# A change to a kernel

A Trainium2 kernel in raw Bass. Each change is traced through the code before it is run; then its result is given, and at the end why.

## The inputs

From the reference program:

~~~python
D_MODEL = 2048
BATCH = 1
SEQ = 256
DEPTH = 1
HEAD_DIM = 128
N_SB_HEADS = 8
N_NSA_HEADS = 8
N_NSA_KV = 2
NSA_GROUP = N_NSA_HEADS // N_NSA_KV
SB_WIDTH = N_SB_HEADS * HEAD_DIM
NSA_WIDTH = N_NSA_HEADS * HEAD_DIM
KV_WIDTH = N_NSA_KV * HEAD_DIM
MIX_WIDTH = SB_WIDTH + NSA_WIDTH
N_GATES = 3 * N_NSA_HEADS
IN_SPLITS = (SB_WIDTH, SB_WIDTH, SB_WIDTH, NSA_WIDTH, KV_WIDTH, KV_WIDTH, KV_WIDTH, KV_WIDTH, KV_WIDTH, KV_WIDTH, N_GATES)
IN_COLS = sum(IN_SPLITS)
Q_BLOCK = 128
CMP_BLOCK = 32
CMP_STRIDE = 16
CMP_HIDDEN = 256
SEL_BLOCK = 64
N_SELECT = 16
SEL_Q_CHUNK = 32
WINDOW = 512
N_BUCKETS = 32
MAX_DISTANCE = 128
PEER_HEADS = 8
PEER_N_KEYS = 128
PEER_N_EXPERTS = PEER_N_KEYS * PEER_N_KEYS
PEER_D_KEY = 256
PEER_TOPK = 16
PEER_TOKEN_CHUNK = 128
EPS = 1e-6
NEG = -1e30
BIG = 1e30
kernel_name = 'hybrid_sb_nsa_peer_layer'
_drawn_inputs = setup_inputs
def setup_inputs(seed: int = 0) -> dict:
    key = jax.random.key(seed)
    ks = jax.random.split(key, 19)
    f32 = jnp.float32
    L = DEPTH
    def nrm(k, shape, scale):
        return jax.random.normal(k, shape, f32) * scale
    def gain(k, shape):
        return 1.0 + 0.02 * jax.random.normal(k, shape, f32)
    return {
        'x': nrm(ks[0], (BATCH, SEQ, D_MODEL), 1.0),
        'norm1_g': gain(ks[1], (L, D_MODEL)),
        'w_in': nrm(ks[2], (L, D_MODEL, IN_COLS), D_MODEL ** -0.5),
        'cmp_pe': nrm(ks[3], (L, CMP_BLOCK, HEAD_DIM), 0.2),
        'cmp_k_w1': nrm(ks[4], (L, CMP_BLOCK * HEAD_DIM, CMP_HIDDEN), (CMP_BLOCK * HEAD_DIM) ** -0.5),
        'cmp_k_w2': nrm(ks[5], (L, CMP_HIDDEN, HEAD_DIM), CMP_HIDDEN ** -0.5),
        'cmp_v_w1': nrm(ks[6], (L, CMP_BLOCK * HEAD_DIM, CMP_HIDDEN), (CMP_BLOCK * HEAD_DIM) ** -0.5),
        'cmp_v_w2': nrm(ks[7], (L, CMP_HIDDEN, HEAD_DIM), CMP_HIDDEN ** -0.5),
        'q_norm_g': gain(ks[8], (L, HEAD_DIM)),
        'k_norm_g': gain(ks[9], (L, HEAD_DIM)),
        'rel_bias_table': nrm(ks[10], (N_BUCKETS, N_NSA_HEADS), 0.5),
        'sb_out_g': gain(ks[11], (L, SB_WIDTH)),
        'nsa_out_g': gain(ks[12], (L, NSA_WIDTH)),
        'w_out': nrm(ks[13], (L, MIX_WIDTH, D_MODEL), MIX_WIDTH ** -0.5),
        'norm2_g': gain(ks[14], (L, D_MODEL)),
        'peer_w_query': nrm(ks[15], (L, D_MODEL, PEER_HEADS * PEER_D_KEY), D_MODEL ** -0.5),
        'peer_sub_keys': nrm(ks[16], (L, PEER_HEADS, 2, PEER_N_KEYS, PEER_D_KEY // 2), (PEER_D_KEY // 2) ** -0.5),
        'peer_expert_u': nrm(ks[17], (L, PEER_N_EXPERTS, D_MODEL), D_MODEL ** -0.5),
        'peer_expert_v': nrm(ks[18], (L, PEER_N_EXPERTS, D_MODEL), 0.5),
    }
def setup_inputs(seed=0):
    import zlib
    import numpy as np
    out = dict(_drawn_inputs(seed))
    spreads = {}
    factors = {'q_norm_g': 3.388,
     'k_norm_g': 3.317,
     'sb_out_g': 28.928,
     'nsa_out_g': 29.453,
     'norm2_g': 16.037}
    for name, (base, spread) in spreads.items():
        noise = np.random.default_rng([zlib.crc32(name.encode()), seed]).standard_normal(out[name].shape)
        drawn = base * np.exp(spread * noise) if base else spread * noise
        out[name] = jnp.asarray(drawn.astype(out[name].dtype))
    for name, factor in factors.items():
        out[name] = (out[name] * factor).astype(out[name].dtype)
    return out
~~~

## The kernel

This version passes the check below. Parts that the changes do not touch are left out, as marked.

~~~python
from contextlib import ExitStack
import numpy as np
import concourse.bass as bass
from concourse import mybir
ALU = mybir.AluOpType
ACT = mybir.ActivationFunctionType
F32 = mybir.dt.float32
F32R = mybir.dt.float32r
U32 = mybir.dt.uint32
AX_X = mybir.AxisListType.X
P = 128
T = 256
D = 2048
TT = T // P
KC = D // P
HD = 128
NH = 8
NG = 2
GROUP = NH // NG
IN_COLS = 5656
EPS = 1e-6
NEG = -1e30
SCALE = HD ** -0.5
CMP_BLOCK, CMP_STRIDE, CMP_HIDDEN = 32, 16, 256
NC = (T - CMP_BLOCK) // CMP_STRIDE + 1
N_BUCKETS, MAX_DISTANCE = 32, 128
# ... lines 27 to 31 left out
COL_KCMP, COL_VCMP, COL_KSLC, COL_VSLC, COL_KWIN, COL_VWIN, COL_GATE = 4096, 4352, 4608, 4864, 5120, 5376, 5632
N_GATES = IN_COLS - COL_GATE
G_NORM1, G_NORM2, G_MIX, G_Q, G_K, G_PE = 0, 16, 32, 48, 49, 50
G_ALL = G_PE + CMP_BLOCK
RAW = 4
SPLIT = 2
STEP = 1024
CHUNK = 512
W_IN_CHUNKS = COL_GATE // CHUNK
STEPS_PER_CHUNK = D * CHUNK // P // STEP
TAIL_STEPS = 2
TAIL_K = KC // TAIL_STEPS
# ... lines 44 to 51 left out
RAW_IN = 0
RAW_CMP = RAW_IN + W_IN_CHUNKS * STEPS_PER_CHUNK
RAW_OUT = RAW_CMP + CMP_STEPS
RAW_QUERY = RAW_OUT + W_CHUNKS * STEPS_PER_CHUNK
RAW_U = RAW_QUERY + W_CHUNKS * STEPS_PER_CHUNK
RAW_V = RAW_U + E_STEPS
SP_IN = 0
SP_TAIL = SP_IN + W_IN_CHUNKS * STEPS_PER_CHUNK
SP_OUT = SP_TAIL + TAIL_STEPS
SP_QUERY = SP_OUT + W_CHUNKS * STEPS_PER_CHUNK
SP_U = SP_QUERY + W_CHUNKS * STEPS_PER_CHUNK
SP_V = SP_U + U_UNITS
# ... lines 64 to 69 stand in the diff
BUILD_STEPS = T // TOKENS_PER_BANK
HEADS = TT * NH
TILES_PER_HEAD = 4
ROUTE_TILES = HEADS * TILES_PER_HEAD
assert NE_T - ROUTE_TILES == BUILD_STEPS
HEAD_OPS = 28
# ... lines 76 to 82 left out
def layer(nc, x, norm1_g, w_in, cmp_pe, cmp_k_w1, cmp_k_w2, cmp_v_w1, cmp_v_w2, q_norm_g, k_norm_g,
          rel_bias_table, sb_out_g, nsa_out_g, w_out, norm2_g, peer_w_query, peer_sub_keys,
          peer_expert_u, peer_expert_v, onehot, out):
    with ExitStack() as ctx:
# ... lines 87 to 89 left out
        def sem(name):
            if name not in sems:
                sems[name] = ctx.enter_context(nc.semaphore(name))
            return sems[name]
# ... lines 94 to 96 left out
        raw = sb("raw", [P, RAW, STEP])
        split_hi = sb("split_hi", [P, SPLIT, STEP], F32R)
        split_lo = sb("split_lo", [P, SPLIT, STEP], F32R)
        ht = sb("ht", [P, KC, 2 * T], F32R)
        ident = sb("ident", [P, P])
# ... lines 102 to 109 left out
        ps = ctx.enter_context(nc.psum_tensor("ps", [P, 8, 512], F32))
        psf = ps[:, :, :].rearrange("p b n -> p (b n)")
# ... lines 112 to 121 left out
        nrstd = tiny(24)
# ... lines 123 to 141 left out
        PROJ = part(TT * IN_COLS).rearrange("p (t n) -> p t n", t=TT)
        MIX = part(TT * D).rearrange("p (t d) -> p t d", t=TT)
        A_XN = A_PROJ + TT * IN_COLS + TT * D
        XN = part(TT * D).rearrange("p (t d) -> p t d", t=TT)
        QKT = part(4 * 512, A_XN).rearrange("p (h n) -> p h n", h=4)
        T1f = part(4 * 384)
        T2f = part(4 * 384)
        T1 = T1f.rearrange("p (h n) -> p h n", h=4)
        T2 = T2f.rearrange("p (h n) -> p h n", h=4)
# ... lines 151 to 153 left out
        A_QT = at_big[0]
        QT = part(NH * T).rearrange("p (h n) -> p h n", h=NH)
        KT = part(2 * NG * T).rearrange("p (b g n) -> p b g n", b=2, g=NG)
        KVC = part(2 * NG * T).rearrange("p (b g n) -> p b g n", b=2, g=NG)
        W2S = part(512).rearrange("p (w n) -> p w n", w=4)
        neg_tri, neg_ones, before = part(P), part(P), part(P)
        cmp_p = KVC.rearrange("p b g n -> p (b g n)")[:, 0:16 * NC]
        SQ = big[:, A_QT:A_QT + 2048]
        SQK = big[:, A_QT + 2048:A_QT + 3072]
        gain_rows = MIX[:, 0, 1536:1536 + P]
        HG = big[:, A_XN:A_XN + 512].rearrange("p (v n) -> p v n", v=2)
# ... lines 165 to 168 left out
        BLK = PROJ[:, :, 0:CMP_BLOCK * 64].rearrange("p v (l n) -> p v l n", l=CMP_BLOCK)
        PCT = PROJ[:, 0, 0:2048].rearrange("p (b n) -> p b n", b=16)
        W_TAIL = MIX[:, 1, BIAS_W:BIAS_W + KC * N_GATES].rearrange("p (k n) -> p k n", k=KC)
        tail_raw = MIX[:, 1, BIAS_W:BIAS_W + KC * N_GATES]
        ROWB = MIX[0:NH, 0, 0:BIAS_W]
        TABLE = MIX[0:N_BUCKETS, 0, 1024:1024 + NH]
        ONEHOT = MIX[0:N_BUCKETS, 1, 0:BIAS_W]
# ... lines 176 to 180 left out
        S = part(4096).rearrange("p (t w n) -> p t w n", t=TT, w=HP)
# ... lines 182 to 208 left out
        hi_done, split_done, split_free = sem("hi_done"), sem("split_done"), sem("split_free")
        acc_free = sem("acc_free")
# ... lines 211 to 213 left out
        def loaded(eng, slot, g):
            eng.wait_ge(raw_loaded[slot], 16 * (g // RAW + 1))
        block = ctx.enter_context(nc.Block())
        @block.sync
        def _(sp):
# ... lines 219 to 232 left out
                sp.dma_start(gain_rows[row:row + n, :], src.rearrange("(a n) -> a n", n=P)).then_inc(sem("gains_loaded"), 16)
            sp.dma_start(gain_rows[G_PE:G_ALL, :], cmp_pe[0]).then_inc(sem("gains_loaded"), 16)
            sp.dma_start(TABLE, rel_bias_table).then_inc(sem("table_loaded"), 16)
            sp.dma_start(ONEHOT, onehot).then_inc(sem("table_loaded"), 16)
            sp.dma_start(W_TAIL, win_k[:, :, COL_GATE:IN_COLS]).then_inc(sem("tail_loaded"), 16)
# ... lines 238 to 242 left out
            for s in range(CMP_STEPS):
                if s < RAW:
                    sp.wait_ge(split_done, SP_TAIL - RAW + s + 1)
                else:
                    sp.wait_ge(cmp_used, s - RAW + 1)
# ... lines 248 to 250 left out
            for s in range(RAW):
                sp.wait_ge(cmp_used, CMP_STEPS - RAW + s + 1)
                load(s, wout_k[:, 2 * s:2 * s + 2, 0:CHUNK], (2, CHUNK))
            for s in range(RAW, STEPS_PER_CHUNK):
                sp.wait_ge(split_done, SP_OUT + s - RAW + 1)
# ... lines 256 to 263 left out
            for s in range(RAW):
                sp.wait_ge(split_done, SP_U + s - RAW + 1)
                load(s, u_rows[s // 2, s % 2])
            with sp.Fori(1, NE_T // 2) as pair:
                i = pair * 2
                for s in range(RAW):
                    sp.wait_ge(u_turned, i * 4 + 2 * (s - RAW + 1))
                    load(s, u_rows[bass.ds(i + s // 2, 1), s % 2].rearrange("a p d -> (a p) d"))
            for s in range(RAW):
                sp.wait_ge(u_turned, U_UNITS - 2 * (RAW - s - 1))
                load(s, v_rows[s // 2, s % 2])
            with sp.Fori(1, NE_T // 2) as pair:
                i = pair * 2
                for s in range(RAW):
                    sp.wait_ge(split_done, i * 2 + s - RAW + SP_V + 1)
# ... lines 279 to 287 left out
        def _(pool):
            made = sem("constants")
            pool.memset(ident[:], 0.0).then_inc(made, 1)
            pool.memset(neg_tri, -1.0).then_inc(made, 1)
            pool.memset(before, 1.0).then_inc(made, 1)
            pool.memset(neg_ones, -1.0).then_inc(made, 1)
# ... lines 294 to 305 left out
            def power(n, v):
                pool.wait_ge(sem("mean_square"), n)
                pool.tensor_tensor(v, v, minus_half[0:v.shape[0], 0:v.shape[1]], ALU.pow).then_inc(sem("inverse_rms"), 1)
            power(1, rstd[:, 0:TT])
            pool.wait_ge(sem("rows_turned"), 1)
            pool.memset(MIX[:, :, 1024:2048], 0.0).then_inc(sem("nsa_cleared"), 1)
            pool.wait_ge(sem("bias_rows"), 1)
# ... lines 313 to 322 stand in the diff
            pool.wait_ge(sem("picks_turned"), 1)
            pool.memset(WACT[:, ROUTE_TILES:NE_T, :], 1.0).then_inc(sem("gates_cleared"), 1)
        @block.scalar
        def _(act):
            act_step = sem("act_step")
            steps = [0]
            def link(ins):
                steps[0] += 1
                ins.then_inc(act_step, 1)
                act.wait_ge(act_step, steps[0])
            def loaded_at(slot, uses):
                act.wait_ge(raw_loaded[slot], 16 * uses)
            def hi_chunk(uses0, n0):
                for s in range(STEPS_PER_CHUNK):
                    loaded_at(s % RAW, uses0 + (s // RAW + 1))
                    act.wait_ge(split_free, n0 + s + 1)
                    act.activation(split_hi[:, s % SPLIT, :], raw[:, s % RAW, :], ACT.Copy).then_inc(hi_done, 1)
            def turned_hi(use, gain0):
                for k in range(KC):
                    if k % 2 == 0:
                        act.wait_ge(sem("rows_turned"), (KC // 2) * use + k // 2 + 1)
                    act.activation(ht[:, k, 0:T], psf[:, k * T:(k + 1) * T], ACT.Copy,
                                   scale=gain_cols[:, gain0 + k:gain0 + k + 1]).then_inc(sem("ht_hi"), 1)
            def squares(src, dst):
                act.activation(XN[:, 1, 0:src.shape[1]], src, ACT.Square, accum_out=dst).then_inc(sem("act_squares"), 1)
            def scale_rows(use, n, src, parts):
                w = D // parts
                act.wait_ge(sem("inverse_rms"), n)
                for h in range(parts):
                    act.activation(XN[:, 1, h * w:(h + 1) * w], src[:, 1, h * w:(h + 1) * w], ACT.Copy,
                                   scale=rstd[:, parts + h:parts + h + 1]).then_inc(sem("rows_normed"), 1)
            act.wait_ge(sem("x_loaded1"), 16)
            squares(X[:, 1, :], ssq[:, 1:2])
            act.wait_ge(sem("gains_turned"), 1)
            link(act.activation(gain_cols[:], psf[:, 0:G_ALL], ACT.Copy))
            act.sem_inc(sem("gains_ready"), 1)
# ... lines 359 to 390 stand in the diff
                act.wait_ge(sem("ns_shifted"), r + 1)
                for h in range(2):
                    for t in range(TT):
                        v = T1r[:, r % 2, h, t * P:(1 + 2 * t) * P]
                        n = 2 * h + t
                        act.activation(v, v, ACT.Exp, bias=round_neg[:, r % 2, n:n + 1],
                                       accum_out=round_sum[:, r % 4, n:n + 1]).then_inc(sem("ns_exp"), 1)
            def round_turned(r):
# ... lines 399 to 401 left out
                act.activation(T2r[:, r % 2].rearrange("p b n -> p (b n)"), psf[:, 4 * 512:4 * 512 + 6 * P], ACT.Copy).then_inc(sem("ns_pt"), 1)
            for r in range(ROUNDS + 1):
                if r < ROUNDS:
                    round_exp(r)
                if r == 1:
                    act.wait_ge(sem("cmp_shifted"), 1)
                    act.activation(cmp_p, cmp_p, ACT.Exp).then_inc(sem("cmp_exp"), 1)
# ... lines 409 to 411 left out
            act.activation(PCT[0:NC].rearrange("p b n -> p (b n)"), psf[0:NC, 0:2048], ACT.Copy).then_inc(sem("cmp_pt"), 1)
# ... lines 413 to 423 left out
            for b in range(2):
                act.wait_ge(sem("pq_turned"), b + 1)
                act.activation(PQT.rearrange("p w n -> p (w n)")[:, b * 2048:(b + 1) * 2048],
                               psf[:, b * 2048:(b + 1) * 2048], ACT.Copy).then_inc(sem("pq_ready"), 1)
            act.wait_ge(sem("keys_turned"), 1)
            act.activation(SKT.rearrange("p w n -> p (w n)"), psf[:, 0:2048], ACT.Copy).then_inc(sem("keys_ready"), 1)
            def unit_part(i, j, u):
                n = i * UNITS + j * UNITS + u
                act.wait_ge(u_turned, n + 1)
                act.wait_ge(split_free, n + SP_U - 1)
                act.activation(unit_hi[:, u * UNIT:(u + 1) * UNIT], ps[:, u, :], ACT.Copy).then_inc(hi_done, 1)
            def gelu(i, j):
                act.wait_ge(sem("s_summed"), i + j + 3)
                act.activation(WACT[:, bass.ds(i + j, 1), :].rearrange("p a c -> p (a c)"),
                               s_sum[:, j % 2, :], ACT.Gelu_apprx_tanh).then_inc(sem("acted"), 1)
# ... lines 439 to 446 left out
            def gelu_before(i):
                act.wait_ge(sem("s_summed"), i + 2)
                act.activation(WACT[:, bass.ds(i - 1, 1), :].rearrange("p a c -> p (a c)"),
                               s_sum[:, 1, :], ACT.Gelu_apprx_tanh).then_inc(sem("acted"), 1)
# ... lines 451 to 455 left out
            act.activation(WACT[:, ROUTE_TILES - 1, :], s_sum[:, 1, :], ACT.Gelu_apprx_tanh).then_inc(sem("acted"), 1)
            act.wait_ge(sem("best_shifted"), 1)
            act.activation(PICK[:, 2], PICK[:, 2], ACT.Exp).then_inc(sem("best_exp"), 1)
            act.preload_act_table(ACT.Gelu_apprx_tanh)
            def build_tile(s, j, first):
# ... lines 461 to 465 left out
                for c in range(TOKENS_PER_BANK):
                    col = s * TOKENS_PER_BANK + j * TOKENS_PER_BANK + c
                    ins = act.activation(one_j[j][:, c * P:(c + 1) * P], iota[:, :], ACT.Abs, scale=-1.0,
                                         bias=picked[:, 1, bass.ds(col, 1)])
# ... lines 470 to 477 left out
                act.activation(one_j[j], one_j[j].bitcast(F32), ACT.Relu, scale=-1.0, bias=1.0).then_inc(sem("onehot_j"), 1)
# ... lines 479 to 485 left out
            act.activation(s_sum[:, 1, :], s_sum[:, 1, :], ACT.Gelu_apprx_tanh).then_inc(sem("acted"), 1)
            def v_tile(i, j):
                act.wait_ge(split_free, i * 2 + 2 * j + SP_V)
                if j == 0:
                    act.wait_ge(sem("gates_built"), BUILD_STEPS + 2)
                act.activation(w_hi[:, j, :], WACT[:, bass.ds(i + j, 1), :].rearrange("p a c -> p (a c)"), ACT.Copy).then_inc(sem("w_hi_done"), 1)
                for f in range(2):
                    slot = 2 * j + f
                    act.wait_ge(raw_loaded[slot], i * 8 + 16 * (RAW_V // RAW + 1))
                    act.wait_ge(split_free, i * 2 + 2 * j + f + SP_V + 1)
                    act.activation(split_hi[:, f, :], raw[:, slot, :], ACT.Copy).then_inc(hi_done, 1)
# ... lines 497 to 501 left out
        def _(dve):
            dve_step = sem("dve_step")
            steps = [0]
            def link(ins):
                steps[0] += 1
                ins.then_inc(dve_step, 1)
                dve.wait_ge(dve_step, steps[0])
            def flag(name, n=1):
                dve.sem_inc(sem(name), n)
            def lo(slot, n, width=STEP):
                dve.wait_ge(hi_done, n + 1)
                dve.tensor_tensor(split_lo[:, slot % SPLIT, 0:width], raw[:, slot, 0:width],
                                  split_hi[:, slot % SPLIT, 0:width].bitcast(F32), ALU.subtract).then_inc(split_done, 1)
            norms = [0]
            def inverse_rms(dst, sums, n):
                norms[0] += 1
                dve.tensor_scalar(dst, sums, 1.0 / n, EPS, ALU.mult, ALU.add).then_inc(sem("mean_square"), 1)
# ... lines 519 to 523 left out
            def scale_rows(src, parts):
                w = D // parts
                for h in range(parts):
                    dve.tensor_scalar(XN[:, 0, h * w:(h + 1) * w], src[:, 0, h * w:(h + 1) * w],
                                      rstd[:, h:h + 1], None, ALU.mult).then_inc(sem("rows_normed"), 1)
            def turned_lo(use, gain0):
                for k in range(KC):
                    if k % 2 == 0:
                        dve.wait_ge(sem("ht_hi"), KC * use + k + 2)
                    dve.scalar_tensor_tensor(out=ht[:, k, T:2 * T], in0=psf[:, k * T:(k + 1) * T],
                                             scalar=gain_cols[:, gain0 + k:gain0 + k + 1],
                                             in1=ht[:, k, 0:T].bitcast(F32), op0=ALU.mult,
                                             op1=ALU.subtract).then_inc(sem("ht_lo"), 1)
            def bank_pair(parity, width):
                return ps[:, 2 * parity:2 * parity + 2, 0:width]
            def to_proj(c, parity, n_end):
                dve.wait_ge(split_free, n_end + 2)
                dve.tensor_copy(PROJ[:, :, bass.ds(c * CHUNK, CHUNK)], bank_pair(parity, CHUNK)).then_inc(acc_free, 1)
            dve.wait_ge(sem("x_loaded0"), 16)
            link(squares(X[:, 0, :], ssq[:, 0:1]))
# ... lines 544 to 546 left out
            dve.memset(s_sum[:], 0.0).then_inc(acc_free, 2)
            dve.wait_ge(sem("bias_mm"), 1)
            link(dve.tensor_copy(ROWB[:, 0:T + 1], ps[0:NH, 7, 0:T + 1]))
            dve.memset(ROWB[:, T + 1:BIAS_W], NEG).then_inc(sem("bias_rows"), 1)
            turned_lo(0, G_NORM1)
            def in_chunk(c, parity, prev):
                for s in range(STEPS_PER_CHUNK):
# ... lines 554 to 578 stand in the diff
                link(ins)
            def nsa_scales():
                link(dve.tensor_reduce(nssq, big[:, A_QT:A_QT + 3072].rearrange("p (h d) -> p h d", d=HD), AX_X, ALU.add))
                norms[0] += 1
                dve.tensor_scalar(nrstd, nssq, 1.0 / HD, EPS, ALU.mult, ALU.add).then_inc(sem("mean_square"), 1)
            def nsa_norm():
                dve.wait_ge(sem("inverse_rms"), norms[0])
                for t in range(TT):
                    v = q_rows[:, t, :].rearrange("p (h d) -> p h d", d=HD)
                    dve.tensor_tensor(v, v, nrstd[:, t * NH:(t + 1) * NH].unsqueeze(2).broadcast_to([P, NH, HD]), ALU.mult)
                for b, col in enumerate((COL_KSLC, COL_KWIN)):
                    for t in range(TT):
                        v = PROJ[:, t, col:col + NG * HD].rearrange("p (g d) -> p g d", d=HD)
                        o = 16 + b * 4 + t * NG
                        ins = dve.tensor_tensor(v, v, nrstd[:, o:o + NG].unsqueeze(2).broadcast_to([P, NG, HD]), ALU.mult)
                ins.then_inc(sem("nsa_normed"), 1)
            def blocks():
                pe = gain_cols[:, G_PE:G_ALL].unsqueeze(2).broadcast_to([P, CMP_BLOCK, NC])
                dve.wait_ge(sem("blocks_cleared"), 2)
                for v in range(2):
                    for g in range(NG):
# ... lines 600 to 606 stand in the diff
            mask4 = before[:, :].unsqueeze(1).broadcast_to([P, 4, P])
            def sb_keys(b):
                dve.wait_ge(sem("sb_q"), b + 1)
# ... lines 610 to 616 stand in the diff
                dve.wait_ge(sem("sb_exp"), b + 1)
                for v in diagonal(T1):
                    dve.scalar_tensor_tensor(out=v, in0=v, scalar=1.0, in1=mask4, op0=ALU.min, op1=ALU.mult).then_inc(sem("sb_a"), 1)
# ... lines 620 to 644 stand in the diff
                dve.wait_ge(sem("ns_s"), r + 1)
                if r >= 2:
                    dve.wait_ge(sem("ns_p_turned"), r - 1)
                for h in range(2):
                    for t in range(TT):
                        a, w = t * P, (1 + t) * P
                        b0 = P * (TT - 1 - t)
                        ins = dve.tensor_tensor_reduce(T1r[:, r % 2, h, a:a + w], ps[:, 2 * (r % 2) + h, a:a + w],
                                                       BIAS[:, 2 * (r % 4) + h, b0:b0 + w], 1.0, -3.0e38, ALU.add, ALU.max,
                                                       round_max[:, r % 2, 2 * h + t:2 * h + t + 1])
                link(ins)
                dve.tensor_scalar(round_neg[:, r % 2], round_max[:, r % 2], -1.0, None, ALU.mult).then_inc(sem("ns_shifted"), 1)
# ... lines 657 to 678 left out
            dve.tensor_tensor(KCV[0:NC, 0], KCV[0:NC, 0], krstd[0:NC].unsqueeze(2).broadcast_to([NC, NG, HD]), ALU.mult).then_inc(sem("kc_ready"), 1)
            round_scores(1)
            dve.wait_ge(sem("kc_turned"), 1)
            dve.tensor_scalar(KCT.rearrange("p g n -> p (g n)"), ps[:, 4, 256:288], gain_cols[:, G_K:G_K + 1], SCALE, ALU.mult, ALU.mult).then_inc(sem("kct_ready"), 1)
# ... lines 683 to 693 left out
            dve.tensor_tensor(cpr, cpr, row_max.unsqueeze(2).broadcast_to([P, 16, NC]), ALU.subtract).then_inc(sem("cmp_shifted"), 1)
# ... lines 695 to 866 left out
            def first_onehot(s, j):
                dve.wait_ge(sem("gates_mm"), s + j + 1)
                for c in range(TOKENS_PER_BANK):
                    col = s * TOKENS_PER_BANK + j * TOKENS_PER_BANK + c
# ... lines 871 to 873 left out
            def apply_gates(s, j):
                dve.wait_ge(sem("gates_mm"), s + j + 2)
                v = WACT_C[:, bass.ds(s * TOKENS_PER_BANK + (j - 1) * TOKENS_PER_BANK, TOKENS_PER_BANK), :]
                dve.tensor_tensor(v, v, ps[:, 6 + (j + 1) % 2, :].rearrange("p (c i) -> p c i", c=TOKENS_PER_BANK), ALU.mult).then_inc(sem("gates_built"), 1)
            def apply_act(s, j):
# ... lines 879 to 881 left out
                dve.tensor_tensor(v, v, s_sum[:, (j + 1) % 2, :], ALU.mult).then_inc(sem("act_applied"), 1)
# ... lines 883 to 909 left out
            with dve.Fori(0, NE_T // 2) as pair:
                i = pair * 2
                for j in range(2):
                    dve.wait_ge(sem("w_hi_done"), i + j + 1)
                    dve.tensor_tensor(w_lo[:, j, :], WACT[:, bass.ds(i + j, 1), :].rearrange("p a c -> p (a c)"),
                                      w_hi[:, j, :].bitcast(F32), ALU.subtract).then_inc(sem("w_lo_done"), 1)
                    for f in range(2):
                        dve.wait_ge(hi_done, i * 2 + 2 * j + f + SP_V + 1)
                        dve.tensor_tensor(split_lo[:, f, :], raw[:, 2 * j + f, :],
                                          split_hi[:, f, :].bitcast(F32), ALU.subtract).then_inc(split_done, 1)
            dve.wait_ge(sem("x1_loaded"), 16)
            dve.wait_ge(split_free, SP_V + E_STEPS + 2)
            for t in range(TT):
                dve.tensor_tensor(X1[:, t, :], X1[:, t, :], psf[:, t * D:(t + 1) * D], ALU.add).then_inc(sem("out_ready"), 1)
        @block.tensor
        def _(pe):
            def turn_rows(use):
                pe.wait_ge(sem("rows_normed"), (2, 6, 8)[use])
                for k in range(KC):
                    for t in range(TT):
                        ins = pe.transpose(psf[:, k * T + t * P:k * T + (t + 1) * P], XN[:, t, k * P:(k + 1) * P], ident[:, :])
                    if k % 2:
                        ins.then_inc(sem("rows_turned"), 1)
            def gemm_step(acc, slot, ks, width, n, last):
                pe.wait_ge(split_done, n + 1)
                for j, k in enumerate(ks):
                    w_h = split_hi[:, slot, j * width:(j + 1) * width]
                    w_l = split_lo[:, slot, j * width:(j + 1) * width]
                    for t in range(TT):
                        h_h = ht[:, k, t * P:(t + 1) * P]
                        h_l = ht[:, k, T + t * P:T + (t + 1) * P]
                        pe.matmul(acc[t], h_h, w_h, start=k == 0, stop=False)
                        pe.matmul(acc[t], h_h, w_l, start=False, stop=False)
                        ins = pe.matmul(acc[t], h_l, w_h, start=False, stop=k == KC - 1)
                ins.then_inc(split_free, 1)
            def gemm_chunk(ch, parity, n0):
                pe.wait_ge(acc_free, ch + 1)
# ... lines 947 to 972 stand in the diff
                return ins
            def sb_turn(b):
                for h in range(4):
                    for s, col in enumerate((COL_QSB, COL_KSB)):
                        ins = turn_head(4 + h, s * T, col + (4 * b + h) * HD)
                ins.then_inc(sem("sb_turned"), 1)
            def sb_scores(b):
# ... lines 980 to 1000 stand in the diff
                ins.then_inc(sem("sb_pv"), 1)
            def compress(v):
                pe.wait_ge(sem("blocks_ready"), 2 * v + 2)
                for s in range(CMP_STEPS // 2):
                    g = v * CMP_STEPS // 2 + s
# ... lines 1006 to 1042 stand in the diff
                for h in range(2):
                    hh = 2 * (r % 4) + h
                    bank = 2 * (r % 2) + h
                    pe.matmul(ps[:, bank, 0:P], QT[:, hh, 0:P], KT[:, r // 4, hh // GROUP, 0:P], start=True, stop=True)
                    ins = pe.matmul(ps[:, bank, P:3 * P], QT[:, hh, P:T], KT[:, r // 4, hh // GROUP, :], start=True, stop=True)
                ins.then_inc(sem("ns_s"), 1)
            def round_turn(r):
# ... lines 1050 to 1052 left out
                for j in range(6):
                    ins = pe.transpose(psf[:, 4 * 512 + j * P:4 * 512 + (j + 1) * P], T1r[:, r % 2, j // 3, (j % 3) * P:(j % 3 + 1) * P], ident[:, :])
                ins.then_inc(sem("ns_p_turned"), 1)
            def round_values(r):
                pe.wait_ge(sem("ns_pt"), r + 1)
                if r >= 2:
                    pe.wait_ge(sem("ns_out"), r - 1)
                for h in range(2):
                    c = (COL_VSLC, COL_VWIN)[r // 4] + (2 * (r % 4) + h) // GROUP * HD
                    o = ps[:, 6 + r % 2, h * T:(h + 1) * T]
                    pe.matmul(o[:, 0:P], T2r[:, r % 2, 3 * h, :], PROJ[:, 0, c:c + HD], start=True, stop=True)
                    pe.matmul(o[:, P:T], T2r[:, r % 2, 3 * h + 1, :], PROJ[:, 0, c:c + HD], start=True, stop=False)
                    ins = pe.matmul(o[:, P:T], T2r[:, r % 2, 3 * h + 2, :], PROJ[:, 1, c:c + HD], start=False, stop=True)
                ins.then_inc(sem("ns_pv"), 1)
            pe.wait_ge(sem("hidden"), 1)
            for v in range(2):
                for f in range(2):
                    ins = pe.transpose(ps[:, 4, (2 * v + f) * 64:(2 * v + f + 1) * 64], HG[0:64, v, f * P:(f + 1) * P], ident[0:64, 0:64])
            ins.then_inc(sem("hidden_turned"), 1)
            pe.wait_ge(sem("sb_out"), 2)
            pe.wait_ge(sem("k_ready"), 1)
            round_scores(0)
            pe.wait_ge(sem("hidden_t"), 1)
            pe.wait_ge(sem("w2_loaded"), 32)
            for v in range(2):
                for g in range(NG):
                    for f in range(2):
                        ins = pe.matmul(ps[0:NC, 5, (v * NG + g) * HD:(v * NG + g + 1) * HD], HGT[:, 2 * v + f, 32 * g:32 * g + NC],
                                        W2S[:, 2 * v + f, :], start=f == 0, stop=f == 1)
# ... lines 1082 to 1085 left out
            for g in range(NG):
                ins = pe.transpose(ps[:, 4, 256 + 16 * g:256 + 16 * g + NC], KCV[0:NC, 0, g, :], ident[0:NC, 0:NC])
# ... lines 1088 to 1110 left out
            pe.wait_ge(sem("ht_lo"), 2 * KC)
# ... lines 1112 to 1116 left out
            pe.wait_ge(sem("ht_lo"), 3 * KC)
# ... lines 1118 to 1121 left out
            pe.wait_ge(acc_free, 2 + CH_QUERY + W_CHUNKS)
# ... lines 1123 to 1140 left out
            pe.sem_inc(sem("s_summed"), 2)
            pe.sem_inc(sem("acted"), 2)
            def turn_unit(i, j, u):
                slot = 2 * (j % 2) + u // 2
                if u % 2 == 0:
                    pe.wait_ge(raw_loaded[slot], i * 8 + 16 * (j // 2 + RAW_U // RAW + 1))
                pe.wait_ge(split_done, i * UNITS + j * UNITS + u + SP_U - 3)
# ... lines 1148 to 1238 left out
~~~

## The check

Each version is built for the chip and then run in the instruction-level simulator with its race detector on. The run must end, and the outputs must be finite and agree with the reference within bounds. A version can fail by a data race, a semaphore race, a deadlock, NaN or inf, wrong values, a read of memory that it has not written, or a refusal by the build. The simulator fills memory that was never written with NaN and refuses most reads of bytes that still belong to an earlier tile. The race detector takes semaphore waits and drains, with what follows from them, as order. Queue order serves between TensorE's matmuls and transposes, except in the row-tile case below; on another engine it does not order a compute instruction's write after an earlier compute instruction's read, whatever the distance. It also counts as data races, when nothing orders them, two engines on one PSUM bank and 32-partition quadrant, reads included; two matmuls from different row tiles of one tiling mode into one bank and quadrant; and two Pool instructions in which different Q7 cores both read or both write the same 16 partitions, the cores being counted from each operand's start partition. A wait on an engine's compute instruction covers its earlier compute instructions. Most reads of SBUF or PSUM bytes last written under another tensor's name are refused, padding included.

## Change 1, to the kernel above

~~~diff
--- before.py
+++ after.py
@@ -64,6 +64,9 @@
 CH_IN, CH_TAIL, CH_OUT = 0, W_IN_CHUNKS, W_IN_CHUNKS + 1
 CH_QUERY = CH_OUT + W_CHUNKS
 BIAS_W = 512
+BESIDE = 3
+BESIDE_STEPS = BESIDE * STEPS_PER_CHUNK
+FIRST_BESIDE = W_IN_CHUNKS - BESIDE
 ROUNDS = 2 * NH // 2
 NE_T = NE // P
 TOKENS_PER_BANK = 4
@@ -313,10 +316,10 @@
             pool.dma_start(bias_dram[:, :, 0:BIAS_W], ROWB.unsqueeze(1).broadcast_to([NH, P, BIAS_W])).then_inc(sem("bias_stored"), 16)
             pool.wait_ge(sem("bias_stored"), 16)
             pool.dma_start(BIAS, bass.AP(tensor=bias_dram.tensor, offset=P, ap=[[BIAS_W, P], [P * (BIAS_W + 1), NH], [1, 384]])).then_inc(sem("bias_loaded"), 16)
-            power(2, nrstd)
             pool.wait_ge(sem("sb_turned"), 2)
             for v in range(2):
                 pool.memset(PROJ[:, v, 0:CMP_BLOCK * 64], 0.0).then_inc(sem("blocks_cleared"), 1)
+            power(2, nrstd)
             power(3, krstd[0:NC])
             power(4, rstd[:, 0:2 * TT])
             power(5, rstd[:, 0:TT])
@@ -359,32 +362,42 @@
             act.wait_ge(sem("act_squares"), 1)
             scale_rows(0, 1, X, 1)
             turned_hi(0, G_NORM1)
-            with act.Fori(0, W_IN_CHUNKS) as c:
+            with act.Fori(0, FIRST_BESIDE) as c:
                 hi_chunk(c * 2 + RAW_IN // RAW, c * STEPS_PER_CHUNK + SP_IN)
+            act.preload_act_table_set("natural_log_exp_and_others")
+            for n in range(BESIDE_STEPS):
+                g = FIRST_BESIDE * STEPS_PER_CHUNK + n
+                loaded(act, g % RAW, RAW_IN + g)
+                act.wait_ge(split_free, SP_IN + g + 1)
+                act.activation(split_hi[:, g % SPLIT, :], raw[:, g % RAW, :], ACT.Copy).then_inc(hi_done, 1)
+                b = n // 12
+                if n % 12 == 1:
+                    act.wait_ge(sem("sb_turned"), b + 1)
+                    act.activation(QKT[:, :, 0:T], ps[:, 4:8, 0:T], ACT.Copy, scale=SCALE).then_inc(sem("sb_q"), 1)
+                if n % 12 == 4:
+                    act.wait_ge(sem("sb_z"), b + 1)
+                    link(act.activation(T1, ps[:, 4:8, 0:384], ACT.Abs))
+                    act.activation(T1f, T1f, ACT.Exp, scale=-1.0).then_inc(sem("sb_exp_abs"), 1)
+                if n % 12 == 5:
+                    act.wait_ge(sem("sb_exp_abs"), b + 1)
+                    act.activation(T1f, T1f, ACT.Ln, bias=1.0).then_inc(sem("sb_ln"), 1)
+                if n % 12 == 9:
+                    act.wait_ge(sem("sb_cumsum"), b + 1)
+                    act.activation(T1, ps[:, 4:8, 0:384], ACT.Exp).then_inc(sem("sb_exp"), 1)
             act.wait_ge(sem("tail_loaded"), 16)
             for s in range(TAIL_STEPS):
                 act.wait_ge(split_free, SP_TAIL + s + 1)
                 act.activation(split_hi[:, s, 0:TAIL_K * N_GATES], tail_raw[:, s * TAIL_K * N_GATES:(s + 1) * TAIL_K * N_GATES], ACT.Copy).then_inc(hi_done, 1)
             act.wait_ge(acc_free, 2 + CH_TAIL + 1)
             act.activation(gates.rearrange("p (t n) -> p t n", t=TT), PROJ[:, :, COL_GATE:IN_COLS], ACT.Exp, scale=-1.0).then_inc(sem("gate_exp"), 1)
-            act.preload_act_table_set("natural_log_exp_and_others")
-            for b in range(2):
-                act.wait_ge(sem("sb_turned"), b + 1)
-                act.activation(QKT[:, :, 0:T], ps[:, 4:8, 0:T], ACT.Copy, scale=SCALE).then_inc(sem("sb_q"), 1)
-                act.wait_ge(sem("sb_z"), b + 1)
-                link(act.activation(T1, ps[:, 0:4, 0:384], ACT.Abs))
-                link(act.activation(T1f, T1f, ACT.Exp, scale=-1.0))
-                act.activation(T1f, T1f, ACT.Ln, bias=1.0).then_inc(sem("sb_ln"), 1)
-                act.wait_ge(sem("sb_cumsum"), b + 1)
-                act.activation(T1, ps[:, 0:4, 0:384], ACT.Exp).then_inc(sem("sb_exp"), 1)
             def q_out(b):
                 act.wait_ge(sem("q_turned"), b + 1)
                 act.activation(QT.rearrange("p h n -> p (h n)")[:, b * 1024:(b + 1) * 1024], psf[:, 6 * 512:8 * 512], ACT.Copy,
                                scale=gain_cols[:, G_Q:G_Q + 1]).then_inc(sem("q_ready"), 1)
             q_out(0)
+            q_out(1)
             act.wait_ge(cmp_used, CMP_STEPS)
-            act.activation(HG[0:64], ps[0:64, 4:6, 0:CMP_HIDDEN], ACT.Gelu_apprx_tanh).then_inc(sem("hidden"), 1)
-            q_out(1)
+            act.activation(HG[0:64], ps[0:64, 0:2, 0:CMP_HIDDEN], ACT.Gelu_apprx_tanh).then_inc(sem("hidden"), 1)
             act.wait_ge(sem("hidden_turned"), 1)
             act.activation(HGT.rearrange("p w n -> p (w n)"), ps[:, 4, 0:256], ACT.Copy).then_inc(sem("hidden_t"), 1)
             def round_exp(r):
@@ -554,25 +567,11 @@
                     lo(s % RAW, c * STEPS_PER_CHUNK + s + SP_IN)
                     if s == 1 and prev:
                         to_proj(c - 1, 1 - parity, c * STEPS_PER_CHUNK + SP_IN)
-            in_chunk(0, 0, False)
-            with dve.Fori(0, W_IN_CHUNKS // 2) as pair:
-                c = pair * 2 + 1
-                in_chunk(c, 1, True)
-                in_chunk(c + 1, 0, True)
-            for s in range(TAIL_STEPS):
-                dve.wait_ge(hi_done, SP_TAIL + s + 1)
-                w = TAIL_K * N_GATES
-                dve.tensor_tensor(split_lo[:, s, 0:w], tail_raw[:, s * w:(s + 1) * w],
-                                  split_hi[:, s, 0:w].bitcast(F32), ALU.subtract).then_inc(split_done, 1)
-            to_proj(W_IN_CHUNKS - 1, (W_IN_CHUNKS - 1) % 2, SP_TAIL)
-            dve.wait_ge(split_free, SP_OUT + 2)
-            dve.tensor_copy(PROJ[:, :, COL_GATE:IN_COLS], bank_pair(CH_TAIL % 2, N_GATES)).then_inc(acc_free, 1)
-            dve.wait_ge(acc_free, 2 + CH_TAIL + 1)
             q_rows = PROJ[:, :, COL_Q:COL_Q + NH * HD]
             gate = gates.rearrange("p (t h r) -> p t h r", t=TT, r=3)
-            def nsa_squares():
-                for t in range(TT):
-                    dve.tensor_tensor(SQ[:, t * 1024:(t + 1) * 1024], q_rows[:, t, :], q_rows[:, t, :], ALU.mult)
+            def q_squares(t):
+                return dve.tensor_tensor(SQ[:, t * 1024:(t + 1) * 1024], q_rows[:, t, :], q_rows[:, t, :], ALU.mult)
+            def k_squares():
                 for b, col in enumerate((COL_KSLC, COL_KWIN)):
                     k_rows = PROJ[:, :, col:col + NG * HD]
                     ins = dve.tensor_tensor(SQK[:, b * 512:(b + 1) * 512].rearrange("p (t n) -> p t n", t=TT), k_rows, k_rows, ALU.mult)
@@ -600,7 +599,6 @@
                         src = KVC[:, v, g, :]
                         windows = bass.AP(tensor=src.tensor, offset=src.offset, ap=[list(src.ap[0]), [1, CMP_BLOCK], [CMP_STRIDE, NC]])
                         dve.tensor_tensor(BLK[:, v, :, 32 * g:32 * g + NC], windows, pe, ALU.add).then_inc(sem("blocks_ready"), 1)
-            dve.wait_ge(sem("constants"), 11)
             def diagonal(v):
                 f = v.rearrange("p h (b n) -> p h b n", n=P)
                 return [f[:, :, b, :] for b in (0, 2)]
@@ -610,7 +608,7 @@
                 dve.tensor_copy(QKT[:, :, T:2 * T], ps[:, 4:8, T:2 * T]).then_inc(sem("sb_k"), 1)
             def sb_softplus(b):
                 dve.wait_ge(sem("sb_ln"), b + 1)
-                link(dve.scalar_tensor_tensor(out=T2, in0=ps[:, 0:4, 0:384], scalar=0.0, in1=T1, op0=ALU.max, op1=ALU.add))
+                link(dve.scalar_tensor_tensor(out=T2, in0=ps[:, 4:8, 0:384], scalar=0.0, in1=T1, op0=ALU.max, op1=ALU.add))
                 for v in diagonal(T2):
                     dve.tensor_tensor(v, v, mask4, ALU.mult).then_inc(sem("sb_softplus"), 1)
             def sb_weights(b):
@@ -620,25 +618,52 @@
             def sb_out(b):
                 dve.wait_ge(sem("sb_pv"), b + 1)
                 dve.tensor_copy(MIX[:, :, b * 512:(b + 1) * 512].rearrange("p t (h d) -> p h t d", h=4),
-                                ps[:, 0:2, :].rearrange("p b (h t d) -> p (b h) t d", h=2, t=TT)).then_inc(sem("sb_out"), 1)
-            sb_keys(0)
+                                ps[:, 4:6, :].rearrange("p b (h t d) -> p (b h) t d", h=2, t=TT)).then_inc(sem("sb_out"), 1)
+            in_chunk(0, 0, False)
+            with dve.Fori(0, FIRST_BESIDE // 2 - 1) as pair:
+                c = pair * 2 + 1
+                in_chunk(c, 1, True)
+                in_chunk(c + 1, 0, True)
+            in_chunk(FIRST_BESIDE - 1, 1, True)
+            dve.wait_ge(sem("constants"), 11)
+            for n in range(BESIDE_STEPS):
+                g = FIRST_BESIDE * STEPS_PER_CHUNK + n
+                lo(g % RAW, SP_IN + g)
+                if n % STEPS_PER_CHUNK == 1:
+                    c = g // STEPS_PER_CHUNK
+                    to_proj(c - 1, (c - 1) % 2, c * STEPS_PER_CHUNK + SP_IN)
+                b = n // 12
+                if n % 12 == 1:
+                    sb_keys(b)
+                if n % 12 == 6:
+                    sb_softplus(b)
+                if n % 12 == 9:
+                    sb_weights(b)
+                if n == 11:
+                    dve.wait_ge(sem("bias_loaded"), 16)
+                    sb_out(0)
+                if n in (14, 15):
+                    q_squares(n - 14)
             dve.wait_ge(sem("cv_turned"), 1)
-            dve.tensor_copy(KVC.rearrange("p b g n -> p (b g n)"), psf[:, 4 * 512:6 * 512]).then_inc(sem("kvc_ready"), 1)
-            nsa_squares()
-            sb_softplus(0)
+            dve.tensor_copy(KVC.rearrange("p b g n -> p (b g n)"), psf[:, 6 * 512:8 * 512]).then_inc(sem("kvc_ready"), 1)
+            for s in range(TAIL_STEPS):
+                dve.wait_ge(hi_done, SP_TAIL + s + 1)
+                w = TAIL_K * N_GATES
+                dve.tensor_tensor(split_lo[:, s, 0:w], tail_raw[:, s * w:(s + 1) * w],
+                                  split_hi[:, s, 0:w].bitcast(F32), ALU.subtract).then_inc(split_done, 1)
+            dve.wait_ge(sem("kvc_ready"), 1)
+            blocks()
+            to_proj(W_IN_CHUNKS - 1, (W_IN_CHUNKS - 1) % 2, SP_TAIL)
+            dve.wait_ge(acc_free, 2 + W_IN_CHUNKS)
+            k_squares()
             nsa_scales()
-            sb_weights(0)
-            sb_keys(1)
-            dve.wait_ge(sem("bias_loaded"), 16)
-            sb_out(0)
-            blocks()
+            dve.wait_ge(split_free, SP_OUT + 2)
+            dve.tensor_copy(PROJ[:, :, COL_GATE:IN_COLS], bank_pair(CH_TAIL % 2, N_GATES)).then_inc(acc_free, 1)
             nsa_norm()
-            sb_softplus(1)
+            sb_out(1)
             dve.wait_ge(sem("gate_exp"), 1)
             link(dve.tensor_scalar(gates, gates, 1.0, None, ALU.add))
             link(dve.reciprocal(gates, gates))
-            sb_weights(1)
-            sb_out(1)
             dve.wait_ge(sem("k_turned"), 1)
             dve.tensor_scalar(KT.rearrange("p b g n -> p (b g n)"), psf[:, 2 * 512:4 * 512], gain_cols[:, G_K:G_K + 1], SCALE, ALU.mult, ALU.mult).then_inc(sem("k_ready"), 1)
             def round_scores(r):
@@ -947,26 +972,6 @@
                 acc = [ps[:, 2 * parity + t, :] for t in range(TT)]
                 for s in range(STEPS_PER_CHUNK):
                     gemm_step(acc, s % SPLIT, (2 * s, 2 * s + 1), CHUNK, n0 + s, s == STEPS_PER_CHUNK - 1)
-            pe.sem_inc(split_free, 2)
-            pe.wait_ge(sem("constants"), 11)
-            pe.wait_ge(sem("gains_loaded"), 16 * 7)
-            pe.transpose(psf[:, 0:G_ALL], gain_rows[0:G_ALL, :], ident[0:G_ALL, 0:G_ALL]).then_inc(sem("gains_turned"), 1)
-            pe.wait_ge(sem("table_loaded"), 32)
-            pe.matmul(ps[0:NH, 7, :], TABLE, ONEHOT, start=True, stop=True).then_inc(sem("bias_mm"), 1)
-            pe.wait_ge(sem("gains_ready"), 1)
-            pe.wait_ge(sem("bias_rows"), 1)
-            turn_rows(0)
-            pe.wait_ge(sem("ht_lo"), KC)
-            with pe.Fori(0, W_IN_CHUNKS // 2) as pair:
-                c = pair * 2
-                gemm_chunk(c, 0, c * STEPS_PER_CHUNK + SP_IN)
-                gemm_chunk(c + 1, 1, c * STEPS_PER_CHUNK + STEPS_PER_CHUNK + SP_IN)
-            gemm_chunk(W_IN_CHUNKS - 1, 0, SP_TAIL - STEPS_PER_CHUNK)
-            pe.wait_ge(acc_free, CH_TAIL + 1)
-            for s in range(TAIL_STEPS):
-                gemm_step([ps[:, 2 + t, 0:N_GATES] for t in range(TT)], s % SPLIT,
-                          range(TAIL_K * s, TAIL_K * (s + 1)), N_GATES, SP_TAIL + s, s == TAIL_STEPS - 1)
-            pe.wait_ge(acc_free, 2 + CH_TAIL + 1)
             def turn_head(bank, o, col):
                 for t in range(TT):
                     ins = pe.transpose(ps[:, bank, o + t * P:o + (t + 1) * P], PROJ[:, t, col:col + HD], ident[:, :])
@@ -980,21 +985,21 @@
                 pe.wait_ge(sem("sb_q"), b + 1)
                 pe.wait_ge(sem("sb_k"), b + 1)
                 for h in range(4):
-                    pe.matmul(ps[:, h, 0:T], QKT[:, h, T:T + P], QKT[:, h, 0:T], start=True, stop=False, skip_group_check=True)
-                    ins = pe.matmul(ps[:, h, T:T + P], QKT[:, h, T + P:2 * T], QKT[:, h, P:T], start=False, stop=False, skip_group_check=True)
+                    pe.matmul(ps[:, 4 + h, 0:T], QKT[:, h, T:T + P], QKT[:, h, 0:T], start=True, stop=False, skip_group_check=True)
+                    ins = pe.matmul(ps[:, 4 + h, T:T + P], QKT[:, h, T + P:2 * T], QKT[:, h, P:T], start=False, stop=False, skip_group_check=True)
                 ins.then_inc(sem("sb_z"), 1)
             def sb_cumsum(b):
                 pe.wait_ge(sem("sb_softplus"), 2 * b + 2)
                 for h in range(4):
-                    pe.matmul(ps[:, h, 0:T], neg_tri[:, :], T2[:, h, 0:T], start=False, stop=False, skip_group_check=True)
-                    pe.matmul(ps[:, h, P:T], neg_ones[:, :], T2[:, h, T:T + P], start=False, stop=False, skip_group_check=True)
-                    ins = pe.matmul(ps[:, h, T:T + P], neg_tri[:, :], T2[:, h, T:T + P], start=False, stop=True, skip_group_check=True)
+                    pe.matmul(ps[:, 4 + h, 0:T], neg_tri[:, :], T2[:, h, 0:T], start=False, stop=False, skip_group_check=True)
+                    pe.matmul(ps[:, 4 + h, P:T], neg_ones[:, :], T2[:, h, T:T + P], start=False, stop=False, skip_group_check=True)
+                    ins = pe.matmul(ps[:, 4 + h, T:T + P], neg_tri[:, :], T2[:, h, T:T + P], start=False, stop=True, skip_group_check=True)
                 ins.then_inc(sem("sb_cumsum"), 1)
             def sb_values(b):
                 pe.wait_ge(sem("sb_a"), 2 * b + 2)
                 for h in range(4):
                     c = COL_VSB + (4 * b + h) * HD
-                    o = ps[:, h // 2, (h % 2) * T:(h % 2 + 1) * T]
+                    o = ps[:, 4 + h // 2, (h % 2) * T:(h % 2 + 1) * T]
                     pe.matmul(o[:, 0:P], T1[:, h, 0:P], PROJ[:, 0, c:c + HD], start=True, stop=True)
                     pe.matmul(o[:, P:T], T1[:, h, P:T], PROJ[:, 0, c:c + HD], start=True, stop=False)
                     ins = pe.matmul(o[:, P:T], T1[:, h, T:T + P], PROJ[:, 1, c:c + HD], start=False, stop=True)
@@ -1006,37 +1011,67 @@
                     loaded(pe, g % RAW, RAW_CMP + g)
                     for j in range(CMP_L):
                         l = CMP_L * s + j
-                        ins = pe.matmul(ps[0:64, 4 + v, 0:CMP_HIDDEN], BLK[:, v, l, :], raw[:, g % RAW, j * CMP_HIDDEN:(j + 1) * CMP_HIDDEN],
+                        ins = pe.matmul(ps[0:64, v, 0:CMP_HIDDEN], BLK[:, v, l, :], raw[:, g % RAW, j * CMP_HIDDEN:(j + 1) * CMP_HIDDEN],
                                         start=l == 0, stop=l == CMP_BLOCK - 1)
                     ins.then_inc(cmp_used, 1)
             def turn_queries(b):
                 for h in range(4):
                     ins = turn_head(6 + h // 2, (h % 2) * T, COL_Q + (4 * b + h) * HD)
                 ins.then_inc(sem("q_turned"), 1)
-            sb_turn(0)
-            sb_scores(0)
-            for v, col in enumerate((COL_KCMP, COL_VCMP)):
-                for g in range(NG):
-                    ins = turn_head(4 + v, g * T, col + g * HD)
-            ins.then_inc(sem("cv_turned"), 1)
-            sb_cumsum(0)
+            pe.sem_inc(split_free, 2)
+            pe.wait_ge(sem("constants"), 11)
+            pe.wait_ge(sem("gains_loaded"), 16 * 7)
+            pe.transpose(psf[:, 0:G_ALL], gain_rows[0:G_ALL, :], ident[0:G_ALL, 0:G_ALL]).then_inc(sem("gains_turned"), 1)
+            pe.wait_ge(sem("table_loaded"), 32)
+            pe.matmul(ps[0:NH, 7, :], TABLE, ONEHOT, start=True, stop=True).then_inc(sem("bias_mm"), 1)
+            pe.wait_ge(sem("gains_ready"), 1)
+            pe.wait_ge(sem("bias_rows"), 1)
+            turn_rows(0)
+            pe.wait_ge(sem("ht_lo"), KC)
+            with pe.Fori(0, FIRST_BESIDE // 2) as pair:
+                c = pair * 2
+                gemm_chunk(c, 0, c * STEPS_PER_CHUNK + SP_IN)
+                gemm_chunk(c + 1, 1, c * STEPS_PER_CHUNK + STEPS_PER_CHUNK + SP_IN)
+            for n in range(BESIDE_STEPS):
+                g = FIRST_BESIDE * STEPS_PER_CHUNK + n
+                c, s = g // STEPS_PER_CHUNK, g % STEPS_PER_CHUNK
+                if s == 0:
+                    pe.wait_ge(acc_free, c + 1)
+                b = n // 12
+                if n % 12 == 0:
+                    if b:
+                        pe.wait_ge(sem("sb_out"), b)
+                    sb_turn(b)
+                if n % 12 == 3:
+                    sb_scores(b)
+                if n % 12 == 8:
+                    sb_cumsum(b)
+                if n % 12 == 10:
+                    sb_values(b)
+                gemm_step([ps[:, 2 * (c % 2) + t, :] for t in range(TT)], s % SPLIT, (2 * s, 2 * s + 1), CHUNK,
+                          SP_IN + g, s == STEPS_PER_CHUNK - 1)
+                if n == BESIDE_STEPS - 2:
+                    for v, col in enumerate((COL_KCMP, COL_VCMP)):
+                        for g2 in range(NG):
+                            ins = turn_head(6 + v, g2 * T, col + g2 * HD)
+                    ins.then_inc(sem("cv_turned"), 1)
+            pe.wait_ge(acc_free, CH_TAIL + 1)
+            for s in range(TAIL_STEPS):
+                gemm_step([ps[:, 2 + t, 0:N_GATES] for t in range(TT)], s % SPLIT,
+                          range(TAIL_K * s, TAIL_K * (s + 1)), N_GATES, SP_TAIL + s, s == TAIL_STEPS - 1)
+            pe.wait_ge(acc_free, 2 + W_IN_CHUNKS)
+            compress(0)
+            pe.wait_ge(sem("nsa_normed"), 1)
             pe.wait_ge(sem("kvc_ready"), 1)
-            sb_turn(1)
-            sb_values(0)
-            pe.wait_ge(sem("sb_out"), 1)
-            sb_scores(1)
-            compress(0)
-            sb_cumsum(1)
-            pe.wait_ge(sem("nsa_normed"), 1)
             turn_queries(0)
-            compress(1)
-            sb_values(1)
+            pe.wait_ge(acc_free, 2 + CH_TAIL + 1)
             for b, col in enumerate((COL_KSLC, COL_KWIN)):
                 for g in range(NG):
                     ins = turn_head(2 + b, g * T, col + g * HD)
             ins.then_inc(sem("k_turned"), 1)
             pe.wait_ge(sem("q_ready"), 1)
             turn_queries(1)
+            compress(1)
             def round_scores(r):
                 if r >= 2:
                     pe.wait_ge(sem("ns_shifted"), r - 1)
~~~

### Trace

1. Hunks in order.
   - Constants: `BESIDE`=3, `BESIDE_STEPS`=24, `FIRST_BESIDE`=11-3=8.
   - Pool: `power(2, nrstd)` moves behind the `blocks_cleared` memsets.
   - ACT: chunk loop cut to 8; steps g=64..87 unrolled with stick-breaking work on banks 4-7; new semaphore `sb_exp_abs`; `q_out(1)` moves before the gelu, which now reads banks 0-1.
   - DVE: chunk loops move down and are split; `nsa_squares` becomes `q_squares`/`k_squares`; softplus reads banks 4-7, `sb_out` reads 4-5; `cv` is read from 6-7; the tail and NSA sequence is reordered.
   - PE: the GEMM moves down and is interleaved; scores, cumsum and values go to banks 4-7, `compress` to banks 0-1, `cv` turns to 6-7; the end is reordered.

2. Chunk counts. `STEPS_PER_CHUNK`=8, so `SP_TAIL`=88, `SP_OUT`=90, `CH_TAIL`=11. DVE runs chunk 0, then `Fori(0, 3)` gives 1..6, then chunk 7, then 24 steps. ACT waits `split_free` at g+1; with the initial 2 that means step g-2 is finished, so the two split slots are safe. `loaded(act, ...)` waits 16*(g//4+1); at g=64 that is 16*17, equal to the old c*2+s//4+1 with c=8. These counts agree.

3. Can the first interleaved head group read `PROJ` too early? At n=0 PE waits `acc_free`>=9, which is 2 plus `to_proj(0..6)`. SB queries, keys and values are the leading 3072 columns, chunks 0-5. This closes. At n=1, ACT waits `sb_turned` and writes `QKT`; DVE waits `sb_q` before reading the same banks. `to_proj(7)` waits `split_free` 66, meaning steps to 63, which PE has issued before n=0.

4. Does the interleaving deadlock? n=3: `sb_scores(0)` needs ACT and DVE work at n=1. ACT n=4 needs `split_free` 69 (gemm n=2) and `sb_z`, issued before gemm n=3. ACT n=5 needs gemm n=3, and orders Ln by `sb_exp_abs`. DVE n=6 needs `sb_ln`. PE n=8 needs `sb_softplus` 2 and `acc_free` 10, given by `to_proj(7)` at n=1. ACT n=9 needs `split_free` 74 (gemm n=7) and `sb_cumsum`. DVE n=9 follows; PE n=10 needs `sb_a` 2; gemm n=9 needs only DVE's `lo` at the head of n=9. DVE n=11 needs `sb_pv` 1. PE n=12 needs `sb_out` 1. Every need points backwards. The second group shifts by 12: n=15, 16, 17, 18, 20, 21, 22, with `acc_free` 11 at n=16 from `to_proj(8)` at n=9. No cycle here.

5. Does `q_squares` at n=14 read Q (chunks 6, 7) without order after DVE's own writes? PE waits `acc_free` 10 at n=8 before `sb_cumsum(0)`; ACT waits `sb_cumsum`; DVE waits `sb_exp` in `sb_weights(0)`. The Trainium skill's Vector engine page says queue order does not make a same-engine read after write safe, so this chain is what closes it.

6. `cv` turns after gemm n=22 write banks 6-7. ACT's last read there is Exp at n=21; `sb_exp`, then `sb_a`, then PE's `sb_values(1)` order it. Chunk 8 columns are covered by `acc_free` 11. DVE copies them after `cv_turned` and waits `kvc_ready` before `blocks()`.

7. Pool move: `blocks()` waits `blocks_cleared` 2 before `nsa_scales` raises `mean_square` to 2. Pool clears `PROJ` 0:2048 after `sb_turned` 2, then does `power(2)`. The order agrees on both sides; PE has read those columns.

8. Tail. The tail gemm waits `acc_free` 12 (`to_proj(9)`), and uses banks 2-3, which are free. `to_proj(10)` waits `split_free` 90; `k_squares` follows a wait on `acc_free` 13, which covers chunk 10. The kept `link(ins)` ends `k_squares` and covers the earlier squares for the reduction. The gate copy waits `split_free` 92.

9. `sb_out(1)` writes `MIX[:, 1, 512:1024]`, over `tail_raw` at 512:896. ACT's reads are covered by `hi_done`; DVE's own reads by `split_done` to PE and `split_free` 92 back to DVE. Closed.

10. `compress(0)` writes bank 0 after `acc_free` 13, so `to_proj(10)` has read it. `turn_queries(0)` writes 6-7 after `kvc_ready`. K turns write 2-3 after `acc_free` 14. `q_out(0)` overwrites `SQ`, ordered by `nsa_normed`. `turn_queries(1)` waits `q_ready` 1. `compress(1)` comes after it, and ACT does `q_out(1)` before waiting `cmp_used`, so no cycle.

11. What protects DVE's read of banks 4-5 in `sb_out(1)`? The read is `ps[:, 4:6, :]`, and the copy itself signals only `sem("sb_out")`, which it brings to 2. DVE places it after `nsa_norm()`. PE's next writer into that range comes after `pe.wait_ge(sem("hidden"), 1)`: `pe.transpose(ps[:, 4, ...], HG[0:64, ...])`. The wait `pe.wait_ge(sem("sb_out"), 2)` stands below those transposes.

12. Is there another path to that order? PE's waits before `hidden` are `nsa_normed` 1, `kvc_ready`, `acc_free` 14, `q_ready` 1, `blocks_ready` 4 and the raw loads. The DVE signals among them all come from instructions in front of `sb_out(1)`. `hidden` is raised by ACT after `cmp_used` 16, itself PE's count; ACT's DVE-derived wait on this stretch is `acc_free` 14, also before `sb_out(1)`. SP's printed waits for the compress loads are `split_done` and `cmp_used`; three lines of that loop are left out, but a wait there on `sb_out` is not shown. `k_ready`, which would cover the read, is also waited below the transposes. No printed path orders the read.

13. Is the pair really conflicting? Both touch bank 4: DVE on all 128 partitions and PE's 64-column transposes with output over all 128 partitions, thus the same quadrants and overlapping columns 0:256. The PSUM page of the Trainium skill says a TensorE write beside a VectorE read in one bank and quadrant raises a collision. Before the change, `sb_out` read banks 0-1, and the wait below the transposes guarded `round_scores(0)`; the relocation moved the read under an earlier writer. Timing may separate them, since `compress(1)` runs between, but that is not order to the detector.

14. Remaining spots: bank 0 for `round_scores(0)`: the gelu read precedes `hidden`, so it is ordered. `HG` overwrites `QKT` after PE's scores, ordered through `cmp_used`. `HGT` copy from bank 4 waits `hidden_turned`.

15. Forecast: the GEMM interleaving, ring counts and the Pool reorder hold. The unguarded pair is DVE's `sb_out(1)` read of bank 4 against PE's `hidden` transposes, present on every schedule as a missing order. A data race, also a PSUM bank conflict, should be reported.

Verdict before the run: it fails with a data race (chance of passing: 7 in 100).

### Result

The version failed with a data race.

~~~text
PsumBankConflict: PSUM bank conflict (core 0): PE WRITE(ps) and the earlier DVE READ(ps) both use PSUM bank 4, partitions 0-31, and nothing orders them: the earlier instruction is DVE instruction #156 and engine PE is only synchronized with DVE instructions through #155.
Prior Instruction I-1698 : DVE TensorCopy wait:S[sb_pv]>=2 out=[dt.float32@big_set+15920:[[32768, 128], [128, 4], [2048, 2], [1, 128]]] in=[dt.float32@ps_set+2048:[[4096, 128], [1, 1024]]]  update:S[sb_out]++1
Current Instruction I-3727 :  PE Matmult wait:S[hidden]>=1 out=[dt.float32@ps_set+2048:[[4096, 128], [1, 64]]] in=[dt.float32@ident_set:[[128, 64], [1, 64]], dt.float32@big_set+19504:[[32768, 64], [1, 128]]] start_tensor_calc=True stop_tensor_calc=True is_transpose=True tile_size=(64, 128) tile_position=(0, 0) 
~~~

## Trying a fix

Step 11 found this fault. In the message, DVE instruction #156 (I-1698, `wait:S[sb_pv]>=2`) is `sb_out(1)` reading `ps[:, 4:6, :]`, and PE's I-3727 is the first 64-column `hidden` transpose into bank 4; PE is ordered only through DVE #155.

~~~diff
--- before.py
+++ after.py
@@ -1100,4 +1100,5 @@
                     ins = pe.matmul(o[:, P:T], T2r[:, r % 2, 3 * h + 2, :], PROJ[:, 1, c:c + HD], start=False, stop=True)
                 ins.then_inc(sem("ns_pv"), 1)
+            pe.wait_ge(sem("sb_out"), 2)
             pe.wait_ge(sem("hidden"), 1)
             for v in range(2):
@@ -1105,5 +1106,4 @@
                     ins = pe.transpose(ps[:, 4, (2 * v + f) * 64:(2 * v + f + 1) * 64], HG[0:64, v, f * P:(f + 1) * P], ident[0:64, 0:64])
             ins.then_inc(sem("hidden_turned"), 1)
-            pe.wait_ge(sem("sb_out"), 2)
             pe.wait_ge(sem("k_ready"), 1)
             round_scores(0)
~~~

With `sb_out` at 2 awaited above the transposes, DVE's read of banks 4 and 5 precedes PE's next writes there. No cycle appears: `sb_out(1)` needs `sb_pv` 2 and work in front of it, none of which needs `hidden`. No count changes, and `round_scores(0)` and the bank 5 matmuls stay below the wait. The remaining risk is a second unordered pair in the reordered tail or in left-out lines that this report hid. Chance of passing: 86 in 100.

The patched version passed the check.

The pass confirms that the order supplied for bank 4 suffices for the check; the patched version was not run on a chip. The patch cures the fault and moves one wait without adding another. It gives up only an overlap of the `hidden` transposes with the copy out of the bank they write. Calling `sb_out(1)` before `nsa_norm()`, so that PE's wait on `nsa_normed` covers it, is another place, but no run tested it.

## Why change 1 failed

The rule is the check's: two engines on one PSUM bank and quadrant need an order. The PSUM page of the Trainium skill makes it real: an overlap raises `PSUM_COLLISION`, and colliding reads mostly get wrong data. Before the change the copy read banks 0-1, and the late wait stood in front of their next writer, `round_scores(0)`. Whether a chip run would overlap here is not known.

The trace in hindsight. Steps 11 and 12 decided it and hold: the copy signals only `sb_out`, and every DVE signal that PE waits for before the transposes is raised by an earlier DVE instruction. Step 13 named the bank, the quadrants and what the late wait guarded before. Step 12 left a doubt over three left-out lines of the compress loads; the message settles it, since it reports that nothing orders the pair. The trace named no second fault, and the pass of the patched version agrees with its closings of the interleaving, the Pool reorder and the tail.

To carry over. When a change moves a PSUM stage to other banks, find for each moved access the accesses of other engines to the new bank and the same quadrants, before it and after it, reads included. Check that a wait, direct or through another engine, orders each pair. The wait that guarded the old bank serves only if it also stands in front of the later access to the new one.
